# A change to a kernel

A Trainium2 kernel in raw Bass. Each change is traced through the code before it is run; then its result is given, and at the end why.

## The inputs

From the reference program:

~~~python
D_MODEL = 1024
BATCH = 1
SEQ = 128
DEPTH = 2
DEC_BATCH = 1
DEC_SEQ = 256
PAST_LEN = 128
GRID_W = 64
N_ATTN_LAYERS = (DEPTH + 1) // 2
N_HYENA_LAYERS = DEPTH // 2
MLA_HEADS = 8
Q_RANK = 384
KV_RANK = 128
NOPE_DIM = 64
ROPE_DIM = 32
V_DIM = 64
QK_DIM = NOPE_DIM + ROPE_DIM
ROPE_THETA = 10000.0
NA_HEADS = 8
NA_HEAD_DIM = 64
NA_KH = 8
NA_KW = 16
NA_KBW = 2 * NA_KW
NA_WIDTH = NA_HEADS * NA_HEAD_DIM
ATTN_IN = Q_RANK + KV_RANK + ROPE_DIM + 3 * NA_WIDTH
ATTN_OUT = MLA_HEADS * V_DIM + NA_WIDTH
Q_BLOCK = 128
HY_ORDER = 2
HY_BANDS = 8
HY_EMB = 1 + 2 * HY_BANDS
HY_FF = 64
HY_SHORT = 3
HY_TARGET = 1e-2
HY_FAST_DECAY = 0.3
HY_SLOW_DECAY = 1.5
HY_MOD_SHIFT = 0.05
N_GROUPS = 4
EXPERTS_PER_GROUP = 8
N_EXPERTS = N_GROUPS * EXPERTS_PER_GROUP
TOP_K = 2
D_EXPERT = 256
EPS = 1e-6
NEG_INF = -1e30
kernel_name = 'hybrid_mla_natten_hyena_hmoe_step'
~~~

The reference program's inputs, by name, type and shape:

~~~text
x_prompt: float32 [1, 128, 1024]
x_sample: float32 [1, 256, 1024]
cache_mla_ckv: float32 [1, 1, 128, 128]
cache_mla_krope: float32 [1, 1, 128, 32]
cache_na_k: float32 [1, 1, 128, 8, 64]
cache_na_v: float32 [1, 1, 128, 8, 64]
c: float32 [1, 1024]
c_ctx: float32 [1024]
ada_w: float32 [2, 1024, 6144]
ada_b: float32 [2, 6144]
norm_mix: float32 [2, 1024]
norm_ffn: float32 [2, 1024]
attn_w_in: float32 [1, 1024, 2080]
mla_q_norm: float32 [1, 384]
mla_kv_norm: float32 [1, 128]
mla_w_q_up: float32 [1, 384, 768]
mla_w_kv_up: float32 [1, 128, 1024]
mla_q_gain: float32 [1, 96]
mla_k_gain: float32 [1, 96]
na_q_gain: float32 [1, 64]
na_k_gain: float32 [1, 64]
na_rpb: float32 [1, 8, 15, 31]
attn_w_out: float32 [1, 1024, 1024]
hy_w_in: float32 [1, 1024, 3072]
hy_b_in: float32 [1, 3072]
hy_conv_w: float32 [1, 3, 3072]
hy_conv_b: float32 [1, 3072]
hy_filt_w1: float32 [1, 17, 64]
hy_filt_b1: float32 [1, 64]
hy_filt_freq: float32 [1, 2, 64]
hy_filt_w2: float32 [1, 64, 64]
hy_filt_b2: float32 [1, 64]
hy_filt_w3: float32 [1, 64, 4096]
hy_skip: float32 [1, 2, 1024]
hy_w_out: float32 [1, 1024, 1024]
moe_w_group: float32 [2, 1024, 4]
moe_b_group: float32 [2, 4]
moe_w_router: float32 [2, 1024, 32]
moe_b_router: float32 [2, 32]
moe_w_gate: float32 [2, 32, 1024, 256]
moe_w_up: float32 [2, 32, 1024, 256]
moe_w_down: float32 [2, 32, 256, 1024]
~~~

## The kernel

This version passes the check below. Parts that the changes do not touch are left out, as marked.

~~~python
import math
from contextlib import ExitStack
import numpy as np
import concourse.bass as bass
from concourse import mybir
F32 = mybir.dt.float32
I32 = mybir.dt.int32
ALU = mybir.AluOpType
ACT = mybir.ActivationFunctionType
AX = mybir.AxisListType.X
P = 128
D = 1024
KC = D // P
SEQ, DEC = 128, 256
T = (SEQ + DEC) // P
NTOK = T * P
PAST = 128
NH = 8
QR, KVR, NOPE, ROPE, VD = 384, 128, 64, 32, 64
QK = NOPE + ROPE
NAD = 64
NAW = NH * NAD
# ... lines 23 to 25 left out
FF = 64
EMB = 17
NG, EPG = 4, 8
NE = NG * EPG
DE = 256
EPS = 1e-6
NEG = -1e30
M = 32
SLOTS = 2 * NTOK
MAXSTEPS = SLOTS // M + NE
# ... lines 36 to 39 left out
RW = RING + 3 * MSLOT
XO = RING + 4 * ESLOT
HO = XO + T * D
HTO = HO + T * D
MODO = HTO + T * D
# ... lines 45 to 50 stand in the diff
STO = MROWO + 768
# ... lines 52 to 58 stand in the diff
    t[:, 384:416] = np.tile(np.eye(M), (4, 1))
    t[:NE, 416:448] = np.triu(np.ones((NE, NE)), 1)
    t[:NE, 448:480] = np.eye(NE)
    quarter = ROPE // 4
    inv = 10000.0 ** (-np.arange(quarter, dtype=np.float32) / quarter)
    tok = np.arange(DEC)
    for i, pos in enumerate((tok // GRID_W, tok % GRID_W)):
        ang = pos.astype(np.float32)[:, None] * inv[None].astype(np.float32)
        for tile in range(2):
            a = ang[tile * P:(tile + 1) * P]
            for half in range(2):
                o = tile * 64 + i * 16 + half * 8
                t[:, 480 + o:488 + o] = np.cos(a)
# ... lines 72 to 77 stand in the diff
    o = 0
    for n in (DEC, SEQ):
        t = np.arange(n, dtype=np.float64)
        w = math.pi * (2 * t + 1) / (2 * n)
        c, s = np.cos(np.outer(t, w)), -np.sin(np.outer(t, w))
# ... lines 83 to 98 left out
class Signal:
    def __init__(self, sem):
        self.sem, self.count = sem, 0
    def by(self, ins, i):
        assert i == self.count, (i, self.count)
        self.count += 1
        ins.then_inc(self.sem, 1)
    def at(self, eng, i):
        eng.wait_ge(self.sem, i + 1)
class Chain:
    def __init__(self, eng, sem):
        self.eng, self.sem, self.n = eng, sem, 0
    def __call__(self, ins):
        self.n += 1
        ins.then_inc(self.sem, 1)
        self.eng.wait_ge(self.sem, self.n)
def build(nc, a, stage=99):
    ctx = ExitStack()
    with ctx:
# ... lines 118 to 124 stand in the diff
                names[name] = Signal(ctx.enter_context(nc.semaphore(name)))
            return names[name]
        def sem(name):
            return ctx.enter_context(nc.semaphore(name))
        def v(off, *dims):
            n = int(np.prod(dims))
            ap = sb[:, off:off + n]
            if len(dims) == 2:
                return ap.rearrange("p (a b) -> p a b", a=dims[0])
            if len(dims) == 3:
                return ap.rearrange("p (a b c) -> p a b c", a=dims[0], b=dims[1])
            if len(dims) == 4:
                return ap.rearrange("p (a b c d) -> p a b c d", a=dims[0], b=dims[1], c=dims[2])
            return ap
        def bc(ap, n, at=1):
            dims = [list(x) for x in ap.ap]
            dims.insert(at, [0, n])
            return bass.AP(ap.tensor, ap.offset, dims)
        def rows(dram, off, n):
# ... lines 144 to 148 left out
        gate = v(MODO + 4 * D, 2, D)
        tab = v(CONST, TAB)
        ident, upper, ones = tab[:, 0:128], tab[:, 128:256], tab[:, 256:384]
        sel = tab[:, 384:416]
        upE, idE = tab[0:NE, 416:448], tab[0:NE, 448:480]
        first4, first32 = tab[:, 608:612], tab[:, 612:644]
        col = v(COLO, 120)
        cT = v(CTO, KC, 32)
        mrow = v(MROWO, 6, P)
        st = v(STO, 260)
        half_ = st[:, 0:8]
        msq, rstd = st[:, 8:16], st[:, 16:24]
        lat_ms, lat_rs = st[:, 24:40].rearrange("p (t c) -> p t c", c=4), st[:, 40:56].rearrange("p (t c) -> p t c", c=4)
# ... lines 162 to 168 stand in the diff
            o = RING + s * ESLOT
            gu = v(o, 2, KC, DE)
            return gu, v(o + 2 * KC * DE, 2, D)
        QT, KT = v(WORK, NH, NTOK), v(WORK + 3072, NH, NTOK + PAST)
        NQT, NKT = v(WORK + 7168, 4, NTOK), v(WORK + 8704, 4, NTOK + PAST)
        V = v(MODO, 4, D)
        bias = v(RW, 2, NH, ROWS, GRID_W)
        LT = v(RW + 4096, 4, NTOK + PAST)
        NB = v(RW + 6144, 2, NH * QK)
# ... lines 178 to 180 left out
        tmp = v(RW + 8192, 2, 512)
# ... lines 182 to 199 left out
        landed = {}
        for n, k in enumerate(items):
# ... lines 202 to 225 stand in the diff
            owner[b] = freed_by
            place[kind, i] = b
            return ps[:, b, :]
        def close(mm, kind, i):
            sig("psum_" + kind).by(mm, i)
        def read(eng, kind, i):
            sig("psum_" + kind).at(eng, i)
            return ps[:, place[kind, i], :]
# ... lines 234 to 237 left out
        for kind, t in units[:6] + [("nv", t) for t in range(3)] + units[6:]:
# ... lines 239 to 242 left out
        for kind, t in units + [("ck", 3)]:
# ... lines 244 to 254 left out
        def router_off():
            return WORK + 6400
# ... lines 257 to 264 stand in the diff
        logit = v(WORK + 6724, T, 36)
        rw = v(WORK + 6832, 768)
# ... lines 267 to 280 stand in the diff
        H2T = v(WORK + 10768, NTOK)
        VT = v(RW, T, D)
        dft = v(RW + 3072, DFT)
        PF, PM = v(RW + 5632, T, 512), v(RW + 7168, T, 512)
        AB = [v(o, 512) for o in (RW + 8704, RW + 9216, HO + 2560, *(RING + i * MSLOT + 4096 for i in range(3)))]
        TM = v(RW + 9728, 2, 512)
# ... lines 287 to 301 left out
        def _(pe):
            def mm(out, lhsT, rhs, start=True, stop=True):
                return pe.matmul(out, lhsT, rhs, start=start, stop=stop, skip_group_check=True)
# ... lines 305 to 452 left out
            def moe(l):
# ... lines 454 to 460 stand in the diff
                    sig("hT").at(pe, (u * 3 + t) * 2 + 1)
                    for k in range(KC):
                        last = mm(o_logit[:, t * 36:(t + 1) * 36], hT[:, k, t * P:(t + 1) * P], WR[:, k, :], k == 0, k == KC - 1)
                close(last, "logit", l)
                sig("choice").at(pe, l)
                both = v(WORK + 6832 + 480, T, NE)
# ... lines 467 to 481 left out
                for k in range(KC):
                    for j, (c0, c1) in enumerate(((0, 512), (512, SLOTS))):
                        i = (l * KC + k) * 2 + j
                        o = open_(pe, "xs", i, [("xs_a" if j == 0 else "xs_d", l * KC + k)])
# ... lines 486 to 533 stand in the diff
                close(pe.transpose(o[:, 0:120], hrow[0:120, :], ident[0:120, 0:120]), "col", 0)
                pe.wait_ge(in_hy, 16 * 7)
                o = open_(pe, "net", 0, [("net", 0)])
                close(mm(o[0:FF, 0:NTOK], w1[0:EMB, :], zT[0:EMB, :]), "net", 0)
# ... lines 538 to 542 left out
                def turn_channels(ct):
                    sig("cv").at(pe, ct)
                    o = open_(pe, "cvT", ct, [("cvT", ct)])
                    for t in range(T):
                        c0 = 1 if t == 0 else 2 + t * P
# ... lines 548 to 635 left out
            pe.wait_ge(in_const, 16)
# ... lines 637 to 653 left out
        def _(dve):
            link = Chain(dve, sem("dve_chain"))
            def tt(o, p, q, op):
                return dve.tensor_tensor(o, p, q, op)
# ... lines 658 to 665 stand in the diff
                dve.wait_ge(sb_loaded, 32 * (u + 1))
                for g in range(2):
                    link(dve.scalar_tensor_tensor(mod[:, g, 1, :], mod[:, g, 1, :], 1.0, gain, ALU.add, ALU.mult))
# ... lines 669 to 688 left out
            def attention():
# ... lines 690 to 696 left out
                for n, (kind, t) in enumerate(units):
# ... lines 698 to 713 left out
                    if n == 5:
                        dve.wait_ge(out_sem, 16)
# ... lines 716 to 736 left out
                    if t in (1, 2):
# ... lines 738 to 742 left out
                        for half in range(2):
                            dst = rt[:, 1].rearrange("p h (c s e) -> p h c s e", c=2, s=2)[:, :, :, half]
                            src = r.rearrange("p h (c s e) -> p h c s e", c=2, s=2)[:, :, :, 1 - half]
                            sn = sin.rearrange("p (c s e) -> p c s e", c=2, s=2)[:, :, half]
                            ins = tt(dst, src, bc(sn, NH, 1), ALU.mult)
                        link(ins)
                        ins = tt(r, rt[:, 0], rt[:, 1], ALU.add)
# ... lines 750 to 772 left out
                        ada_row(l * 12 + n)
# ... lines 774 to 780 stand in the diff
                sig("logit").at(dve, l)
                G, E = logit[:, :, 0:NG], logit[:, :, NG:36]
                sc = v(WORK + 6832, 48)
# ... lines 784 to 812 left out
                wt = [wtok[:, 0:3], wtok[:, 3:6]]
# ... lines 814 to 817 left out
                o = read(dve, "count", l)
                ci = cc[0:NE, 2 * P:3 * P].bitcast(I32)
                dve.tensor_copy(cc[0:NE, 0:P], o[0:NE, 0:P])
                link(dve.tensor_scalar(ci, o[0:NE, 0:P], float(M - 1), None, ALU.add))
# ... lines 822 to 830 stand in the diff
                pos = v(WORK + 6832 + 576, 12)
                for q, oh in enumerate((oh1, oh2)):
                    link(tt(both, oh, EL, ALU.mult))
                    link(dve.tensor_reduce(pos[:, q * 3:q * 3 + 3], both, AX, ALU.add))
                sig("iota").at(dve, l)
                for t in range(T):
                    link(dve.tensor_scalar(PH[:, t, :], iota, pos[:, t:t + 1], None, ALU.is_equal))
                    ins = dve.scalar_tensor_tensor(PH[:, t, :], iota, pos[:, 3 + t:4 + t], PH[:, t, :], ALU.is_equal, ALU.add)
                    if t == T - 1:
                        sig("onehot").by(ins, l)
# ... lines 841 to 874 stand in the diff
                    norm(2, T - 1)
            def hyena():
                sig("col").by(dve.tensor_copy(col, read(dve, "col", 0)[:, 0:120]), 0)
# ... lines 878 to 882 left out
                for i in range(2):
                    o = read(dve, "net", i)
                    dst, k = f1[0:FF, :], f3[0:FF, :]
                    ins = dve.tensor_scalar(dst, o[0:FF, 0:NTOK], fcol[0:FF, 2 * i:2 * i + 1], fcol[0:FF, 2 * i + 1:2 * i + 2], ALU.add, ALU.mult)
# ... lines 887 to 992 left out
        def _(act):
            link = Chain(act, sem("act_chain"))
            def store(dst, src):
                n_out[0] += 16
                act.dma_start(dst, src).then_inc(out_sem, 16)
# ... lines 998 to 1015 left out
            def attention():
# ... lines 1017 to 1049 left out
                def turned(kind, t):
                    for j in range(2 if kind in "qk" else 1):
# ... lines 1052 to 1054 left out
                        if kind in "qk":
                            dst, o = (QT if kind == "q" else KT)[0:QK, 4 * j:4 * j + 4, ts_], o[0:QK]
                        else:
                            dst = (NQT if kind == "nq" else NKT)[:, :, ts_]
                        sig("uT").by(act.activation(dst, o, ACT.Copy), i)
                square_unit(0)
                for n, (kind, t) in enumerate(units):
                    if n + 1 < len(units):
                        if units[n + 1] == ("q", 0):
# ... lines 1064 to 1066 left out
                            for tt_ in range(4):
                                o = read(act, "latT", tt_).rearrange("p (c t) -> p c t", c=4)
                                c0 = 0 if tt_ < T else 3
# ... lines 1070 to 1074 left out
                turned("ck", 3)
                sig("lat").at(act, 0)
# ... lines 1077 to 1087 stand in the diff
                        n = nkeys(heads[j][1])
                        o = read(act, "PT", j)
# ... lines 1090 to 1108 left out
            def moe(l):
# ... lines 1110 to 1112 left out
                sig("choice").at(act, l)
                sig("gexp").by(act.activation(sc[:, 20:23], sc[:, 20:23], ACT.Exp), l)
# ... lines 1115 to 1170 stand in the diff
                    sig("arg").at(act, i)
                    dst = f2 if i == 0 else H2T
                    sig("sin").by(act.activation(dst[0:FF, 0:NTOK], f1[0:FF, :], ACT.Sin), i)
                sig("col").at(act, 0)
                def channels_out(ct):
                    o = read(act, "cvT", ct)
                    dst = (VT if ct < 8 else X1)[:, :, (ct % 8) * P:(ct % 8 + 1) * P]
# ... lines 1178 to 1187 left out
                for b in range(4):
                    for t in range(T):
                        for dr in range(2):
# ... lines 1191 to 1195 left out
                            src = PF[:, t, :] if dr == 0 else TM[:, t % 2, :]
                            sig("abs").by(act.activation(AB[i % 6], src, ACT.Abs), i)
# ... lines 1198 to 1204 stand in the diff
            sig("cexp").by(act.activation(v(WORK + 16, 2, KC), v(WORK, 2, KC), ACT.Exp, scale=-1.0), 0)
            if stage >= 1:
                for dst, nme, n in ((qn, "mla_q_norm", QR), (kvn, "mla_kv_norm", KVR), (nqg, "na_q_gain", NAD),
                                    (nkg, "na_k_gain", NAD), (qg, "mla_q_gain", QK), (kg, "mla_k_gain", QK)):
                    act.dma_start(dst, rows(a[nme], 0, n)).then_inc(in_gains, 16)
# ... lines 1210 to 1232 left out
            if stage >= 4:
                for t in range(T):
                    sig("xffn").at(act, 3 + t)
                    dst = a["y_prompt"].rearrange("b t d -> (b t) d") if t == 0 else \
                        a["y_sample"].rearrange("b (t p) d -> (b t) p d", p=P)[t - 1]
                    store(dst, x[:, t, :])
            act.wait_ge(out_sem, n_out[0])
        @block.gpsimd
        def _(pool):
            link = Chain(pool, sem("pool_chain"))
# ... lines 1243 to 1246 left out
            def moe(l):
                sig("h").at(pool, (2 * l + 1) * 3 + 2)
                link(pool.iota(iota.bitcast(I32), [[1, SLOTS]], base=0, channel_multiplier=0))
                sig("iota").by(pool.tensor_copy(iota, iota.bitcast(I32)), l)
                sig("iota").at(pool, l)
                link(pool.memset(XS[:, :, SLOTS:800], 0.0))
# ... lines 1253 to 1258 stand in the diff
                    with pool.Fori(0, n) as j:
                        first = nc.s_assert_within(o + j * M, 0, SLOTS,
# ... lines 1261 to 1278 stand in the diff
                    sig("ms").at(pool, u * 3 + t)
                    power(rstd[:, t:t + 1], msq[:, t:t + 1], 1, "rstd", u * 3 + t)
            rms(0)
            if stage >= 1:
# ... lines 1283 to 1285 left out
                for dst, nme in ((cin[:, 0:KVR], "cache_mla_ckv"), (cin[:, KVR:], "cache_mla_krope")):
                    pool.dma_start(dst, a[nme].rearrange("b a t c -> (b a t) c")).then_inc(in_ctx, 16)
# ... lines 1288 to 1311 left out
        def _(sp):
            def load(k):
# ... lines 1314 to 1322 left out
                elif k[0] == "win":
                    c0, w = (0, WIN0) if k[1] == 0 else (WIN0 + NAW * (k[1] - 1), NAW)
                    sp.dma_start(item(n, KC, w), a["attn_w_in"][0].rearrange("(p k) n -> p k n", k=KC)[:, :, c0:c0 + w]).then_inc(s, 16)
# ... lines 1326 to 1335 left out
            def wait_used(eng, k):
# ... lines 1337 to 1348 left out
                elif k[0] == "w3":
                    sig("psum_filt").at(eng, 23)
            def store_mod(l, j):
                c0, n = ((0, 4), (4, 2), (6, 4), (10, 2))[j]
                m0 = l * 12 + c0
# ... lines 1354 to 1391 stand in the diff
            sig("cT").at(sp, 0)
            load_mod(0, 0)
# ... lines 1394 to 1407 left out
            if stage >= 2:
                sig("OT").at(sp, NU // 2 - 1)
                sp.wait_ge(out_sem, 64)
                load_mod(0, 1)
                load_router(0)
                sig("xmix").at(sp, 5)
                load_experts(0)
# ... lines 1415 to 1429 stand in the diff
                sp.dma_start(w1[0:EMB, :], a["hy_filt_w1"][0]).then_inc(in_hy, 16)
                sp.dma_start(w2[0:FF, :], a["hy_filt_w2"][0]).then_inc(in_hy, 16)
                for i, src in enumerate((a["hy_filt_b1"][0], a["hy_filt_freq"][0, 0], a["hy_filt_b2"][0], a["hy_filt_freq"][0, 1])):
                    sp.dma_start(fcol[0:FF, i:i + 1], src.rearrange("(p o) -> p o", o=1)).then_inc(in_hy, 16)
# ... lines 1434 to 1438 left out
                def window(ch):
                    for t in range(T):
                        sp.dma_start(WN[:, t, :], a["win"][t * P:(t + 1) * P, ch * 512:(ch + 1) * 512]).then_inc(in_win, 16)
                    for o in range(2):
                        sp.dma_start(SK[:, o, :], rows(a["hy_skip"], o * D + ch * 512, 512)).then_inc(in_win, 16)
# ... lines 1444 to 1451 left out
            if stage >= 4:
# ... lines 1453 to 1456 left out
                load_experts(1)
# ... lines 1458 to 1464 stand in the diff
    w = rpb[0][:, 7 - 2 * t - half + r, dx]
    return np.ascontiguousarray(w.transpose(1, 2, 3, 0, 4, 5)).reshape(P, 2 * NH * ROWS * GRID_W)
INPUTS = ["x_prompt", "x_sample", "cache_mla_ckv", "cache_mla_krope", "cache_na_k", "cache_na_v", "c", "c_ctx",
# ... lines 1468 to 1487 left out
~~~

## The check

Each version is built for the chip and then run in the instruction-level simulator with its race detector on. The run must end, and the outputs must be finite and agree with the reference within bounds. A version can fail by a data race, a semaphore race, a deadlock, NaN or inf, wrong values, a read of memory that it has not written, or a refusal by the build. The simulator fills memory that was never written with NaN and refuses most reads of bytes that still belong to an earlier tile.

## Change 1, to the kernel above

~~~diff
--- before.py
+++ after.py
@@ -45,6 +45,7 @@
 WORK = MODO + 6 * D
 CONST = WORK + 11200
 TAB = 644
+XTAB = 128
 COLO = CONST + TAB
 CTO = COLO + 120
 MROWO = CTO + 256
@@ -52,7 +53,7 @@
 TOTAL = STO + 260
 DFT = 2560
 def table():
-    t = np.zeros((P, TAB), np.float32)
+    t = np.zeros((P, TAB + XTAB), np.float32)
     t[:, 0:128] = np.eye(P)
     t[:, 128:256] = np.triu(np.ones((P, P)), 1)
     t[:, 256:384] = 1.0
@@ -72,6 +73,10 @@
                 t[:, 512 + o:520 + o] = np.sin(a) * (-1.0 if half == 0 else 1.0)
     t[:, 608:612] = np.arange(NG, 0, -1)
     t[:, 612:644] = np.arange(NE, 0, -1)
+    e = np.arange(NE)
+    t[:NE, 644:676] = (e[:, None] < e[None]) & (e[:, None] % 4 == e[None] % 4)
+    t[:, 676] = np.arange(P) % M
+    t[:, 677:677 + MAXSTEPS + 1] = M * (np.arange(MAXSTEPS + 1) - 1)
     return t
 def dft_table():
     out = np.zeros((P, DFT), np.float32)
@@ -118,7 +123,6 @@
         sb = ctx.enter_context(nc.sbuf_tensor("arena", [P, TOTAL], F32))
         ps = ctx.enter_context(nc.psum_tensor("banks", [P, 8, 512], F32))
         mod_d = nc.dram_tensor("mod_rows", (2, 2, 6 * D), F32).ap()
-        y_d = [nc.dram_tensor(f"expert_rows{l}", ((MAXSTEPS + 1) * M, D), F32).ap() for l in range(2)]
         names = {}
         def sig(name):
             if name not in names:
@@ -162,7 +166,6 @@
         hms, hrs = st[:, 56:72].rearrange("p (b h) -> p b h", b=2), st[:, 72:88].rearrange("p (b h) -> p b h", b=2)
         negmax, rsum = st[:, 88:96], st[:, 96:104]
         wtok = st[:, 104:112]
-        ppos = st[:, 112:120].bitcast(I32)
         def item(n, *dims):
             return v(RING + (n % 3) * MSLOT, *dims)
         def expert(s):
@@ -202,24 +205,23 @@
             loads[n % 3] += 16 * ndma.get(k[0], 1)
             landed[k] = loads[n % 3]
         item_loaded = [sem(f"item_loaded{i}") for i in range(3)]
-        expert_loaded = [sem(f"expert_loaded{i}") for i in range(4)]
-        expert_free = [sem(f"expert_free{i}") for i in range(4)]
-        mod_stored = [sem(f"mod_stored{i}") for i in range(8)]
-        gathered = [sem(f"gathered{i}") for i in range(6)]
+        gu_loaded = [sem(f"gu_loaded{i}") for i in range(4)]
+        down_loaded = [sem(f"down_loaded{i}") for i in range(4)]
+        gu_free = [sem(f"gu_free{i}") for i in range(4)]
+        down_free = [sem(f"down_free{i}") for i in range(4)]
+        mod_stored = [sem(f"mod_stored{i}") for i in range(4)]
         step = {n: [sem(f"{n}{l}") for l in range(2)] for n in (
-            "moe_x", "moe_pg", "moe_g", "moe_pt", "moe_e", "moe_dve", "moe_a", "moe_py", "moe_y")}
-        rows_stored = [[sem(f"rows_stored{l}_{i}") for i in range(5)] for l in range(2)]
+            "moe_x", "moe_pg", "moe_g", "moe_pt", "moe_e", "moe_dve", "moe_a", "moe_py", "moe_y", "moe_share", "moe_move")}
         in_const, in_x, in_c, in_bias, in_gains, in_ctx, in_ctxv = (
             sem(n) for n in ("in_const", "in_x", "in_c", "in_bias", "in_gains", "in_ctx", "in_ctxv"))
         sb_loaded, gate_loaded, gain_loaded, route_loaded = (
             sem(n) for n in ("sb_loaded", "gate_loaded", "gain_loaded", "route_loaded"))
-        rows_filled = sem("rows_filled")
         in_dft, in_win, in_hy, in_rows = (sem(n) for n in ("in_dft", "in_win", "in_hy", "in_rows"))
-        out_sem, pool_out = sem("outputs_stored"), sem("pool_out")
+        out_sem = sem("outputs_stored")
         n_out = [0]
         place, owner, turn = {}, [None] * 8, [0]
-        def open_(pe, kind, i, freed_by):
-            b = turn[0] % 8
+        def open_(pe, kind, i, freed_by, bank=None):
+            b = turn[0] % 8 if bank is None else bank
             turn[0] += 1
             for name, j in owner[b] or ():
                 sig(name).at(pe, j)
@@ -257,8 +259,6 @@
         def steps_of(eng, e):
             return (eng.value_load(tbi[0:1, bass.ds(e, 1)], min_val=1, max_val=MAXPER),
                     eng.value_load(tbi[0:1, bass.ds(e + NE, 1)], min_val=0, max_val=MAXSTEPS))
-        def extra_of(eng, e):
-            return eng.value_load(tbi[0:1, bass.ds(e + 3 * NE, 1)], min_val=0, max_val=MAXSTEPS)
         XS = v(WORK, KC, 800)
         WR = v(WORK + 6400, KC, 36)
         brt = v(WORK + 6688, 36)
@@ -267,14 +267,18 @@
         iota = v(WORK + 7600, 768)
         xcur = v(WORK + 8368, KC, M)
         gsb = v(WORK + 8624, 2, P, 2)
-        ysb = [v(WORK + o, DE) for o in (6832, 7088, 7344, 7600, 7856)]
+        ysb, yprev = v(WORK + 6832, DE), v(WORK + 7088, DE)
+        posr, wr, parts = (v(HTO + 768 * i, 2, NTOK) for i in range(3))
+        share, share_last = v(HTO + 2304, NTOK), v(HTO + 2304 + NTOK, NTOK)
+        diag = v(HTO + 1536, 4, T, P)
         ex, e1, e2 = (v(WORK + 9392 + 64 * i, 2, M) for i in range(3))
         aT = v(WORK + 9584, 2, M)
         tbi = v(WORK + 9840, 128).bitcast(I32)
         cc = v(WORK, 4 * P)
-        pref = v(WORK + 9744, 96)
+        xtab = v(WORK + 9136, XTAB)
+        slot_of_part, first_row = xtab[:, 32:33], xtab[:, 33:33 + MAXSTEPS + 1]
+        pref = v(WORK + 9968, 128)
         PH = v(MODO, T, SLOTS)
-        YG = [v(HO, T, D), v(HTO, T, D)]
         X1, X2T = v(WORK, T, D), v(WORK + 3072, 8, 386)
         KF = v(WORK + 6160, 6, 512)
         Z1 = v(WORK + 9232, T, 512)
@@ -454,7 +458,7 @@
                 u = 2 * l + 1
                 transposes(u, (0,))
                 o_logit = open_(pe, "logit", l, [("logit", l)])
-                pe.wait_ge(route_loaded, 64 * (l + 1))
+                pe.wait_ge(route_loaded, 80 * (l + 1))
                 for t in range(T):
                     if t + 1 < T:
                         transposes(u, (t + 1,))
@@ -486,48 +490,89 @@
                         for t in range(T):
                             last = mm(o[:, 0:c1 - c0], h[:, t, k, :], PH[:, t, c0:c1], t == 0, t == T - 1)
                         close(last, "xs", i)
-                pg, pt, py = (open_(pe, n, l, [("moe_end", l)]) for n in ("pg", "pt", "py"))
+                for r in range(4):
+                    i = l * 4 + r
+                    o = open_(pe, "rows", i, [("posr" if r < 2 else "wr", l * 2 + r % 2)])
+                    sig("diag").at(pe, i)
+                    for t in range(T):
+                        last = mm(o[:, t * P:(t + 1) * P], ones, diag[:, r, t, :])
+                    close(last, "rows", i)
+                first = turn[0]
+                acc = []
+                for i in range(6):
+                    t, hf = i // 2, i % 2
+                    acc.append((("acc", l * 6 + i), [("xffn", l * 3 + t)], (first + 2 + i) % 8))
+                pg, pt = (open_(pe, n, l, [("moe_end", l)], (first + i) % 8) for i, n in enumerate(("pg", "pt")))
+                py = pt[:, P:P + DE]
                 s_ = {k: q[l] for k, q in step.items()}
                 pe.sem_inc(s_["moe_pg"], 1)
-                def down_product(g, down):
-                    pe.wait_ge(s_["moe_a"], g)
-                    pe.wait_ge(s_["moe_y"], g)
-                    for f in range(2):
-                        for q in range(4):
-                            last = mm(py[32 * q:32 * q + 32, 0:DE], aT[:, f, :], down[:, f, q * DE:(q + 1) * DE], f == 0, f == 1)
-                    last.then_inc(s_["moe_py"], 1)
-                def hidden(g, slot, before):
+                pe.sem_inc(s_["moe_pt"], 1)
+                def hidden(g, slot):
                     gu = expert(slot)[0]
                     pe.wait_ge(s_["moe_x"], g + 1)
                     for k in range(KC):
                         c = slice(32 * (k % 4), 32 * (k % 4) + 32)
                         last = mm(pg[c, :].rearrange("p (i n) -> p i n", i=2), xcur[:, k, :], gu[:, :, k, :], k < 4, k >= 4)
                     last.then_inc(s_["moe_pg"], 1)
-                    if before is not None:
-                        down_product(g, expert(before)[1])
+                def down_product(g, slot):
+                    down = expert(slot)[1]
+                    pe.wait_ge(s_["moe_a"], g)
+                    for f in range(2):
+                        for q in range(4):
+                            last = mm(py[32 * q:32 * q + 32, :], aT[:, f, :], down[:, f, q * DE:(q + 1) * DE], f == 0, f == 1)
+                    last.then_inc(s_["moe_py"], 1)
+                def shared_out(shares, rows_, start):
+                    for i in range(T):
+                        for q in range(4):
+                            t, hf = (i + q % 2) % T, q // 2
+                            o = ps[:, place["acc", l * 6 + t * 2 + hf], (q % 2) * DE:(q % 2 + 1) * DE]
+                            last = mm(o, shares[32 * q:32 * q + 32, t * P:(t + 1) * P], rows_[32 * q:32 * q + 32, :], start, False)
+                    return last
                 def summed(g):
                     pe.wait_ge(s_["moe_g"], g + 1)
+                    pe.wait_ge(s_["moe_y"], g + 1)
                     for c in range(4):
                         last = mm(pt[:, c * M:(c + 1) * M], gsb[:, c // 2, :, c % 2], sel)
                     last.then_inc(s_["moe_pt"], 1)
+                def one_step(g, slot, before):
+                    hidden(g, slot)
+                    down_product(g, before)
+                    pe.wait_ge(s_["moe_share"], g)
+                    pe.wait_ge(s_["moe_move"], g + 1)
+                    shared_out(share, yprev, False)
+                    summed(g)
                 def four_experts(r, first):
                     n, b = steps_of(pe, r * 4)
                     for s in range(4):
-                        pe.wait_ge(expert_loaded[s], (r + 1) * 48 + l * 48 * (NE // 4))
-                        hidden(b, s, None if first and s == 0 else (s - 1) % 4)
+                        pe.wait_ge(gu_loaded[s], (r + 1) * 32 + l * 32 * (NE // 4))
+                        if first and s == 0:
+                            hidden(b, s)
+                            for k, freed_by, bank in acc:
+                                open_(pe, *k, freed_by, bank)
+                            sig("zeroed").at(pe, l)
+                            shared_out(share, ysb, True)
+                            summed(b)
+                        else:
+                            one_step(b, s, (s - 1) % 4)
                         following = steps_of(pe, r * 4 + s + 1) if s < 3 else None
-                        summed(b)
+                        pe.wait_ge(down_loaded[s], (r + 1) * 16 + l * 16 * (NE // 4))
                         with pe.If_ne(pe.to_reg(n), 1):
                             with pe.Fori(1, n) as j:
-                                hidden(b + j, s, s)
-                                summed(b + j)
+                                one_step(b + j, s, s)
                         if s < 3:
                             n, b = following
                 four_experts(0, True)
                 with pe.Fori(1, NE // 4) as r:
                     four_experts(r, False)
                 n, b = steps_of(pe, NE - 1)
-                down_product(n + b, expert(3)[1])
+                g = n + b
+                down_product(g, 3)
+                pe.wait_ge(s_["moe_share"], g)
+                pe.wait_ge(s_["moe_move"], g + 1)
+                shared_out(share, yprev, False)
+                sig("share_last").at(pe, l)
+                pe.wait_ge(s_["moe_y"], g + 1)
+                sig("shared").by(shared_out(share_last, ysb, False), l)
             def hyena():
                 pe.wait_ge(in_rows, 80)
                 o = open_(pe, "col", 0, [("col", 0)])
@@ -658,8 +703,8 @@
             def ada_row(m):
                 o = read(dve, "ada", m)
                 if m >= 6:
-                    g = [0, 0, 0, 0, 1, 1, 2, 2, 2, 2, 3, 3][(m - 6) % 12] + 4 * ((m - 6) // 12)
-                    dve.wait_ge(mod_stored[g], 64)
+                    g = [0, 0, 0, 0, 1, 1, 2, 2, 2, 2, 3, 3][(m - 6) % 12]
+                    dve.wait_ge(mod_stored[g], 64 * ((m - 6) // 12 + 1))
                 sig("ada_row").by(dve.tensor_copy(mrow[:, m % 6, :], o[:, 0:P]), m)
             def scales(u):
                 dve.wait_ge(gain_loaded, 16 * (u + 1))
@@ -774,7 +819,7 @@
             def moe(l):
                 both = v(WORK + 6832 + 480, T, NE)
                 o = read(dve, "logit", l)
-                dve.wait_ge(route_loaded, 64 * (l + 1))
+                dve.wait_ge(route_loaded, 80 * (l + 1))
                 ov = o[:, 0:108].rearrange("p (t c) -> p t c", t=T)
                 ins = tt(logit, ov, bc(brt, T, 1), ALU.add)
                 sig("logit").by(ins, l)
@@ -822,9 +867,8 @@
                 link(dve.tensor_scalar(ci, ci, int(math.log2(M)), None, ALU.logical_shift_right))
                 sig("count").by(dve.tensor_scalar(cc[0:NE, P:2 * P], ci, 1.0, None, ALU.max), l)
                 o = read(dve, "pref", l)
-                link(dve.tensor_copy(pref, o[:, 0:96]))
-                dve.scalar_tensor_tensor(tbi[:, 96:128], pref[:, 32:64], -float(NE), first32, ALU.add, ALU.add)
-                sig("pref").by(dve.tensor_copy(tbi[:, 0:96], pref), l)
+                link(dve.tensor_copy(pref[:, 0:96], o[:, 0:96]))
+                sig("pref").by(dve.tensor_copy(tbi[:, 0:96], pref[:, 0:96]), l)
                 o = read(dve, "rank", l)
                 rv = o[:, 0:T * NE].rearrange("p (t e) -> p t e", t=T)
                 link(tt(EL, rv, bc(pref[:, 64:96], T, 1), ALU.add))
@@ -841,34 +885,61 @@
                 link(dve.scalar_tensor_tensor(EL, bc(pref[:, 32:64], T, 1), float(M), rv, ALU.mult, ALU.add))
                 for q, oh in enumerate((oh1, oh2)):
                     link(tt(both, oh, EL, ALU.mult))
-                    link(dve.tensor_reduce(pos[:, 6 + q * 3:9 + q * 3], both, AX, ALU.add))
-                sig("pos").by(dve.tensor_scalar(ppos[:, 0:6], pos[:, 6:12], float(M), None, ALU.add), l)
+                    ins = dve.tensor_reduce(pos[:, 6 + q * 3:9 + q * 3], both, AX, ALU.add)
+                    if q == 0:
+                        link(ins)
+                sig("pos").by(ins, l)
+                sig("pos").at(dve, l)
+                for r, c in enumerate((pos[:, 6:9], pos[:, 9:12], wt[0], wt[1])):
+                    for t in range(T):
+                        ins = dve.tensor_scalar(diag[:, r, t, :], ident, c[:, t:t + 1], None, ALU.mult)
+                    sig("diag").by(ins, l * 4 + r)
                 for k in range(KC):
                     o = read(dve, "xs", (l * KC + k) * 2 + 1)
                     sig("xs_d").by(dve.tensor_copy(XS[:, k, 512:SLOTS], o[:, 0:SLOTS - 512]), l * KC + k)
+                for r in range(2):
+                    sig("posr").by(dve.tensor_scalar(posr[:, r, :], read(dve, "rows", l * 4 + r)[:, 0:NTOK], slot_of_part, None,
+                                                     ALU.subtract), l * 2 + r)
+                dve.memset(yprev, 0.0)
+                link(dve.memset(ysb, 0.0))
+                sig("posr").at(dve, l * 2 + 1)
+                sig("wr").at(dve, l * 2 + 1)
+                sig("zeroed").by(dve.memset(share, 0.0), l)
                 pt = ps[:, place["pt", l], :]
                 s_ = {k: q[l] for k, q in step.items()}
                 ptv = pt[:, 0:4 * M].rearrange("p (u f m) -> p u f m", u=2, f=2)
+                def shares(g):
+                    c = nc.s_assert_within(g, 0, MAXSTEPS, skip_runtime_bounds_check_because="a step is one of MAXSTEPS")
+                    return dve.scalar_tensor_tensor(parts, posr, first_row[:, bass.ds(c, 1)], wr, ALU.is_equal, ALU.mult)
                 with dve.Fori(0, NE) as e:
                     n, b = steps_of(dve, e)
                     with dve.Fori(0, n) as j:
-                        dve.wait_ge(s_["moe_e"], b + j + 1)
+                        g = b + j
+                        dve.wait_ge(s_["moe_e"], g + 1)
                         dve.tensor_scalar(e1, ex, 1.0, None, ALU.add).then_inc(s_["moe_dve"], 1)
-                        dve.wait_ge(s_["moe_dve"], (b + j) * 3 + 1)
+                        dve.wait_ge(s_["moe_dve"], g * 4 + 1)
                         dve.reciprocal(e2, e1).then_inc(s_["moe_dve"], 1)
-                        dve.wait_ge(s_["moe_dve"], (b + j) * 3 + 2)
+                        dve.wait_ge(s_["moe_dve"], g * 4 + 2)
                         tt(e1, ptv[:, 0], e2, ALU.mult).then_inc(s_["moe_dve"], 1)
-                        dve.wait_ge(s_["moe_dve"], (b + j) * 3 + 3)
+                        dve.wait_ge(s_["moe_dve"], g * 4 + 3)
                         tt(aT, ptv[:, 1], e1, ALU.mult).then_inc(s_["moe_a"], 1)
+                        shares(g).then_inc(s_["moe_dve"], 1)
+                        dve.wait_ge(s_["moe_dve"], g * 4 + 4)
+                        tt(share, parts[:, 0, :], parts[:, 1, :], ALU.add).then_inc(s_["moe_share"], 1)
+                n, b = steps_of(dve, NE - 1)
+                link(shares(n + b))
+                sig("share_last").by(tt(share_last, parts[:, 0, :], parts[:, 1, :], ALU.add), l)
                 if l == 0:
                     scales(2)
                 dve.wait_ge(gate_loaded, 32 * (2 * l + 2))
+                sig("shared").at(dve, l)
                 for t in range(T):
-                    sig("weighted").at(dve, l * 3 + t)
-                    y1, y2 = YG[0][:, t, :], YG[1][:, t, :]
-                    link(dve.scalar_tensor_tensor(y1, y2, wtok[:, 3 + t:4 + t], y1, ALU.mult, ALU.add))
-                    link(tt(y1, y1, gate[:, min(t, 1), :], ALU.mult))
-                    sig("xffn").by(tt(x[:, t, :], x[:, t, :], y1, ALU.add), l * 3 + t)
+                    for hf in range(2):
+                        o = ps[:, place["acc", l * 6 + t * 2 + hf], :]
+                        c = slice(hf * 512, (hf + 1) * 512)
+                        link(tt(tmp[:, hf, :], o, gate[:, min(t, 1), c], ALU.mult))
+                        ins = tt(x[:, t, c], x[:, t, c], tmp[:, hf, :], ALU.add)
+                    sig("xffn").by(ins, l * 3 + t)
                     if l == 0 and t >= 1:
                         norm(2, t - 1)
                 if l == 0:
@@ -1077,11 +1148,6 @@
                 store(a["new_mla_ckv"].rearrange("b a t c -> (b a t) c"), lat[:, 0, QR:QR + KVR])
                 store(a["new_mla_krope"].rearrange("b a t c -> (b a t) c"), lat[:, 0, QR + KVR:WIN0])
                 store(a["new_na_v"].rearrange("b a t h d -> (b a t) (h d)"), V[:, 0, NAW:])
-                spare = a["x_sample"].rearrange("b t d -> (b t) d")
-                for l in range(2):
-                    for r0, n in ((0, M), (NE + 1, 256), (NE + 9, 256), (NE + 17, 256)):
-                        r0 = r0 * M
-                        act.dma_start(y_d[l][r0:r0 + n, :], spare[0:n, :]).then_inc(rows_filled, 16)
                 for i in range(NU + 2):
                     if 1 <= i <= NU:
                         j = i - 1
@@ -1115,56 +1181,47 @@
                 for k in range(KC):
                     o = read(act, "xs", (l * KC + k) * 2)
                     sig("xs_a").by(act.activation(XS[:, k, 0:512], o, ACT.Copy), l * KC + k)
-                pg, pt, py = (ps[:, place[n, l], :] for n in ("pg", "pt", "py"))
+                for r in range(2):
+                    sig("wr").by(act.activation(wr[:, r, :], read(act, "rows", l * 4 + 2 + r)[:, 0:NTOK], ACT.Copy), l * 2 + r)
+                pg, pt = (ps[:, place[n, l], :] for n in ("pg", "pt"))
+                py = pt[:, P:P + DE]
                 s_ = {k: q[l] for k, q in step.items()}
                 sig("pref").at(act, l)
                 act.sem_inc(s_["moe_y"], 1)
-                stored = rows_stored[l]
-                act.wait_ge(rows_filled, 128)
-                act.sem_inc(stored[0], 16)
-                act.sem_inc(stored[4], 16)
-                sig("pos").at(act, l)
-                def rows_out(g, buf, uses):
-                    if uses is not None:
-                        act.wait_ge(stored[buf], uses * 16)
+                sig("zeroed").at(act, l)
+                def rows_out(g, last_of):
                     act.wait_ge(s_["moe_py"], g)
-                    act.activation(ysb[buf], py[:, 0:DE], ACT.Copy).then_inc(s_["moe_y"], 1)
-                    act.wait_ge(s_["moe_y"], g + 1)
-                    row = nc.s_assert_within(g * M, 0, MAXSTEPS * M,
-                                             skip_runtime_bounds_check_because="a step is one of MAXSTEPS")
-                    act.dma_start(y_d[l][bass.ds(row, M), :].rearrange("s (q c) -> q s c", q=4), ysb[buf])\
-                       .then_inc(stored[buf], 16)
+                    if last_of is not None:
+                        act.sem_inc(down_free[last_of], 1)
+                    act.wait_ge(s_["moe_move"], g + 1)
+                    act.activation(ysb, py, ACT.Copy).then_inc(s_["moe_y"], 1)
                 def gates(g):
                     act.wait_ge(s_["moe_pg"], g + 2)
                     act.activation(gsb.rearrange("p i q f -> p (i q f)"), pg, ACT.Copy).then_inc(s_["moe_g"], 1)
-                    act.wait_ge(s_["moe_pt"], g + 1)
+                def sigmoid(g):
+                    act.wait_ge(s_["moe_pt"], g + 2)
                     act.activation(ex, pt[:, 0:2 * M].rearrange("p (f m) -> p f m", f=2), ACT.Exp, scale=-1.0).then_inc(s_["moe_e"], 1)
                 def four_experts(r, first):
                     n, b = steps_of(act, r * 4)
                     for s in range(4):
                         gates(b)
                         if not (first and s == 0):
-                            act.wait_ge(s_["moe_py"], b)
-                            act.sem_inc(expert_free[(s - 1) % 4], 1)
-                            rows_out(b, s, r if s == 0 or not first else None)
+                            rows_out(b, (s - 1) % 4)
+                        sigmoid(b)
                         following = steps_of(act, r * 4 + s + 1) if s < 3 else None
                         with act.If_ne(act.to_reg(n), 1):
-                            x0 = extra_of(act, r * 4 + s)
                             with act.Fori(1, n) as j:
                                 gates(b + j)
-                                rows_out(b + j, 4, x0 + j)
+                                rows_out(b + j, None)
+                                sigmoid(b + j)
+                        act.sem_inc(gu_free[s], 1)
                         if s < 3:
                             n, b = following
                 four_experts(0, True)
                 with act.Fori(1, NE // 4) as r:
                     four_experts(r, False)
                 n, b = steps_of(act, NE - 1)
-                rows_out(n + b, 0, NE // 4)
-                act.sem_inc(expert_free[3], 1)
-                for t in range(T):
-                    act.wait_ge(gathered[l * 3 + t], 32)
-                    y1 = YG[0][:, t, :]
-                    sig("weighted").by(act.activation(y1, y1, ACT.Copy, scale=wtok[:, t:t + 1]), l * 3 + t)
+                rows_out(n + b, 3)
                 act.activation(ex, ex, ACT.Copy).then_inc(sig("moe_end").sem, 1)
             def hyena():
                 for i in range(2):
@@ -1198,7 +1255,7 @@
             for g, n in enumerate(("c_ctx", "c")):
                 src = a[n] if g == 0 else a[n].rearrange("b d -> (b d)")
                 act.dma_start(v(WORK, 2, KC)[:, g, :], src.rearrange("(p k) -> p k", k=KC)).then_inc(in_c, 16)
-            act.dma_start(tab, a["tab"]).then_inc(in_const, 16)
+            act.dma_start(tab, a["tab"][:, 0:TAB]).then_inc(in_const, 16)
             act.dma_start(x[:, 0, :], a["x_prompt"].rearrange("b t d -> (b t) d")).then_inc(in_x, 16)
             act.dma_start(x[:, 1:3, :], a["x_sample"].rearrange("b (t p) d -> p (b t) d", p=P)).then_inc(in_x, 16)
             act.wait_ge(in_c, 32)
@@ -1253,6 +1310,10 @@
                 sig("xs_a").at(pool, (l + 1) * KC - 1)
                 sig("xs_d").at(pool, (l + 1) * KC - 1)
                 s_ = {k: q[l] for k, q in step.items()}
+                sig("zeroed").at(pool, l)
+                def moved():
+                    two = [ap.rearrange("p (a b) -> p a b", a=2) for ap in (yprev, ysb)]
+                    return pool.tensor_tensor(*two, bc(ones, 2), ALU.mult)
                 with pool.Fori(0, NE) as e:
                     n, b = steps_of(pool, e)
                     o = pool.value_load(tbi[0:1, bass.ds(e + 2 * NE, 1)], min_val=0, max_val=SLOTS)
@@ -1261,18 +1322,11 @@
                                                    skip_runtime_bounds_check_because="a step starts at a slot of its expert")
                         pool.wait_ge(s_["moe_pg"], b + j + 1)
                         pool.tensor_copy(xcur, XS[:, :, bass.ds(first, M)]).then_inc(s_["moe_x"], 1)
-                n, _ = steps_of(pool, NE - 1)
-                sig("pos").at(pool, l)
-                pool.wait_ge(rows_stored[l][0], (NE // 4 + 1) * 16)
-                for i in range(1, 4):
-                    pool.wait_ge(rows_stored[l][i], NE // 4 * 16)
-                pool.wait_ge(rows_stored[l][4], (extra_of(pool, NE - 1) + n) * 16)
-                link(pool.tensor_tensor(half_, half_, ones[:, 0:8], ALU.mult))
-                for t in range(T):
-                    for q in range(2):
-                        pool.indirect_dma_start(YG[q][:, t, :], None, y_d[l],
-                                                bass.IndirectOffsetOnAxis(ap=ppos[:, q * 3 + t:q * 3 + t + 1], axis=0))\
-                            .then_inc(gathered[l * 3 + t], 16)
+                        pool.wait_ge(s_["moe_pt"], b + j + 1)
+                        moved().then_inc(s_["moe_move"], 1)
+                n, b = steps_of(pool, NE - 1)
+                pool.wait_ge(s_["moe_pt"], b + n + 1)
+                moved().then_inc(s_["moe_move"], 1)
             link(pool.memset(half_, -0.5))
             def rms(u):
                 for t in range(T):
@@ -1354,38 +1408,44 @@
                 sig("ada_row").at(sp, m0 + n - 1)
                 dst = mod_d[l].rearrange("r (c g x) -> g r c x", c=12, g=4)
                 for g in range(4):
-                    sp.dma_start(dst[g, :, c0:c0 + n, :], mrow[32 * g:32 * g + 2, m0 % 6:m0 % 6 + n, :]).then_inc(mod_stored[l * 4 + j], 16)
+                    sp.dma_start(dst[g, :, c0:c0 + n, :], mrow[32 * g:32 * g + 2, m0 % 6:m0 % 6 + n, :]).then_inc(mod_stored[j], 16)
             def load_mod(l, sub):
                 u = 2 * l + sub
-                sp.wait_ge(mod_stored[l * 4 + 2 * sub], 64)
+                sp.wait_ge(mod_stored[2 * sub], 64 if (l, sub) == (0, 0) else 128)
                 for g in range(2):
                     sp.dma_start(v(MODO + g * 2 * D, 2 * D), rows(mod_d, (l * 2 + g) * 6 * D + sub * 3 * D, 2 * D)).then_inc(sb_loaded, 16)
                 src = a["norm_mix"] if sub == 0 else a["norm_ffn"]
                 sp.dma_start(gain, rows(src, l * D, D)).then_inc(gain_loaded, 16)
             def load_gate(l, sub):
-                sp.wait_ge(mod_stored[l * 4 + 2 * sub + 1], 64)
+                sp.wait_ge(mod_stored[2 * sub + 1], 64 if (l, sub) == (0, 0) else 128)
                 for g in range(2):
                     sp.dma_start(gate[:, g, :], rows(mod_d, (l * 2 + g) * 6 * D + sub * 3 * D + 2 * D, D)).then_inc(gate_loaded, 16)
             def load_experts(l):
-                def one(s, e):
+                def one(s, e, uses):
                     gu, down = expert(s)
-                    for w, dst, k in ((a["moe_w_gate"], gu[:, 0], KC), (a["moe_w_up"], gu[:, 1], KC), (a["moe_w_down"], down, 2)):
-                        src = w[l, bass.ds(e, 1)].rearrange("o (p k) n -> p (o k) n", k=k)
-                        sp.dma_start(dst, src).then_inc(expert_loaded[s], 16)
+                    if uses is not None:
+                        sp.wait_ge(gu_free[s], uses)
+                    for w, dst in ((a["moe_w_gate"], gu[:, 0]), (a["moe_w_up"], gu[:, 1])):
+                        src = w[l, bass.ds(e, 1)].rearrange("o (p k) n -> p (o k) n", k=KC)
+                        sp.dma_start(dst, src).then_inc(gu_loaded[s], 16)
+                    if uses is not None:
+                        sp.wait_ge(down_free[s], uses)
+                    src = a["moe_w_down"][l, bass.ds(e, 1)].rearrange("o (p k) n -> p (o k) n", k=2)
+                    sp.dma_start(down, src).then_inc(down_loaded[s], 16)
                 for s in range(4):
-                    one(s, s)
+                    one(s, s, None)
                 if l == 0:
                     sig("psum_xs").at(sp, 2 * KC - 1)
                     load_mod(1, 0)
                 with sp.Fori(1, NE // 4) as r:
                     for s in range(4):
-                        sp.wait_ge(expert_free[s], r + l * (NE // 4))
-                        one(s, r * 4 + s)
+                        one(s, r * 4 + s, r + l * (NE // 4))
             def load_router(l):
                 sp.dma_start(WR[:, :, 0:NG], a["moe_w_group"][l].rearrange("(p k) n -> p k n", k=KC)).then_inc(route_loaded, 16)
                 sp.dma_start(WR[:, :, NG:36], a["moe_w_router"][l].rearrange("(p k) n -> p k n", k=KC)).then_inc(route_loaded, 16)
                 sp.dma_start(brt[:, 0:NG], rows(a["moe_b_group"], l * NG, NG)).then_inc(route_loaded, 16)
                 sp.dma_start(brt[:, NG:36], rows(a["moe_b_router"], l * NE, NE)).then_inc(route_loaded, 16)
+                sp.dma_start(xtab, a["tab"][:, TAB:TAB + XTAB]).then_inc(route_loaded, 16)
             for k in items0[:5]:
                 load(k)
             store_mod(0, 0)
@@ -1415,15 +1475,13 @@
                 load_gate(0, 1)
             if stage >= 3:
                 for i, k in enumerate(items1[:3]):
-                    sp.wait_ge(expert_free[i], NE // 4)
+                    sp.wait_ge(down_free[i], NE // 4)
                     load(k)
-                sp.wait_ge(expert_free[3], NE // 4)
+                sp.wait_ge(down_free[3], NE // 4)
                 for c, (nme, n) in enumerate((("hy_b_in", 24), ("hy_conv_b", 24))):
                     sp.dma_start(hrow[24 * c:24 * c + 24, :], a[nme].rearrange("o (c p) -> (o c) p", p=P)).then_inc(in_rows, 16)
                 for tap in range(3):
                     sp.dma_start(hrow[48 + 24 * tap:72 + 24 * tap, :], a["hy_conv_w"][0, tap].rearrange("(c p) -> c p", p=P)).then_inc(in_rows, 16)
-                for t in range(T):
-                    sp.wait_ge(gathered[t], 32)
                 sp.dma_start(dft, a["dft"]).then_inc(in_dft, 16)
                 sig("h").at(sp, 8)
                 sp.dma_start(zT[0:EMB, :], a["zt"]).then_inc(in_hy, 16)
@@ -1458,7 +1516,7 @@
                 load_gate(1, 1)
             else:
                 for s in mod_stored:
-                    sp.wait_ge(s, 64)
+                    sp.wait_ge(s, 128)
 def bias_windows(rpb):
     half, q, t, r, c = np.ix_(range(2), range(GRID_W), range(2), range(ROWS), range(GRID_W))
     dx = np.clip(c - q + 15, 0, RPB_X - 1)
~~~

### Trace

1. Hunks in order.
 - `table` gains 128 columns; `y_d` and `ppos` go.
 - Expert semaphores split into `gu_*` and `down_*`; `mod_stored` shrinks from 8 to 4; `open_` takes a bank.
 - New SBUF views: `ysb`, `yprev`, `posr`, `wr`, `parts`, `share`, `share_last`, `diag`, `xtab`; `pref` moves.
 - PE: `rows` matmuls, six `acc` banks, `py` inside the `pt` bank, `shared_out`.
 - DVE: diag, posr, shares, final gate from PSUM. ACT: `wr`, `ysb` only. Pool: `moved`, no gathers.
 - SP: split expert loads, `xtab` load, `gathered` waits removed, thresholds 64/128.

2. SBUF intervals. `gsb` is WORK+8624..9136, `xtab` 9136..9264, `ex` starts at 9392. `tbi` is 9840..9968, `pref` 9968..10096. In HTO: `posr` 0..768, `wr` 768..1536, `parts` 1536..2304, `share` 2304..2688, `share_last` 2688..3072, with `diag` over 1536..3072. HTO holds T*D = 3072, so all fit.

3. Can `share` overwrite `diag` while PE reads it? The memset follows `sig("posr").at(dve, l * 2 + 1)` and `sig("wr").at(dve, l * 2 + 1)`. The second `wr` follows the read of rows 3, so all four `rows` groups have completed. Closed. `diag` itself overwrites `hT`, whose last matmuls feed the logits that DVE has already read.

4. `xtab` on its first load lies over `NKT` (8704..10752). `load_router(0)` follows `OT` and `load_mod(0, 1)`, which overwrites all of `V`, the neighbourhood values included. That placement requires attention to be over, so `NKT` is dead too. For l=1 the range crosses the end of `KF` and the start of `Z1`; the waits before that call are left out.

5. Table indices: file column 676 is `xtab[32]`, and 677 is `xtab[33]`. MAXSTEPS = 24+32 = 56, so `first_row` has 57 columns, 33..89. The index `n+b` is at most 56. `first_row[0]` is -32 while `posr` is at least -31, so `shares(0)` gives zero. `route_loaded` has five DMAs per layer, which is 80.

6. PSUM banks, with F = `turn[0]` after `rows`: pg is F, pt F+1, acc F+2..F+7. Eight distinct banks. The last four acc banks belonged to `rows`, and `open_` waits on their posr/wr. DVE and ACT make those before needing any hidden product, so no cycle. `turn` ends at F+8, so later opens find `moe_end`, then `xffn`, as owners.

7. `py` shares pt's bank. `down_product(g)` waits `moe_a >= g`, after DVE's last read of `ptv` and ACT's read for `ex`. `summed(g)` waits `moe_y >= g+1`, after ACT read `py`. The start flags of `summed` clear bits only after `py` is complete and read. No bank overlap between engines follows.

8. `shared_out(..., True)` starts two groups of columns in each bank, and the second clears the first's written bits, as the Trainium skill's PSUM page warns. Does a partial sum vanish? `share` and `ysb` are zero then, so both halves hold zero; the next matmul overwrites zero or adds to zero. The result is equal. Closed.

9. Can different row tiles meet in one acc bank? For i=0, q=1 writes bank (t1, hf0); for i=1, q=0 writes that bank three matmuls later. The tensor page gives start offsets near 4 ns for row tiles, and the PSUM page says such meetings collide on silicon. The staggering keeps adjacent instructions apart but not provably these. Each address always gets the same q, and matmuls complete in program order, so no address is unordered. This remains a bank risk if the detector times row tiles.

10. Pipeline, g=0: `moe_pg` 1, `moe_pt` 1, `moe_y` 1. Pool copies xcur, then moves with `moe_pt >= 1`; move becomes 1. PE runs hidden, zeroes acc, `summed(0)` makes pt 2. ACT's sigmoid waits 2. DVE makes aT and share(0).
 g=1: `down_product(1)` yields step 0. PE waits share 1, move 2, and adds zero shares. ACT writes ysb = step 0 after move 2; `moe_y` becomes 2; `summed(1)`.
 g=2: `moved` puts step 0 in `yprev`; `share` from `shares(1)` uses first_row[1] = 0, which is step 0. They agree.
 End G=n+b: `yprev` is step G-2 with `shares(G-1)`; `share_last` uses first_row[G] and `ysb` holds G-1. Every step is summed once. The last Pool wait is G+1, and pt reaches G+1.

11. Reuse: DVE writes `share` at g only after `moe_e`, which follows `summed(g)`, after PE read it. Pool writes `yprev` after `summed(g-1)`; ACT writes `ysb` after the move. `moe_dve` increments four per step, matching waits 4g+1..4g+4. After the last loop trip `shares(n + b)` rewrites `parts` just after `tt(share, ...)` read it. This is write-after-read on one engine with no wait between; the vector page's stale-data warning concerns read-after-write. The later `tmp` reuse is write-after-read too, but there a `link` wait stands between.

12. Layout: `ysb` partition 32q+m holds columns q*DE; output bank hf=q//2 at (q%2)*DE is column q*DE. `posr` subtracts p % 32. Correct. `bc(ones, 2)` is 2×128, matching `moved`, and all its operands are SBUF, legal for Pool.

13. Expert loads: gu 32 and down 16 per use. `gu_free` comes after `moe_pg`, `down_free` after `moe_py`. Each slot gets 8 per layer, slot 3's last from the final `rows_out`. SP waits r + 8l. The final waits of 8 before hyena loads match. `down_free` also shows the gu reads of its own slot finished, since PE is in order.

14. `mod_stored`: can a layer 1 store help meet 64? `ada_row(10)` waits `mod_stored[1] >= 64` before `ada_row(16)` exists, and store (1,1) needs row 17. m=18 waits for 128 on index 0. Increments of two layers cannot mix. That layer 1 rows precede `load_mod(0, 1)` lies in left-out lines.

15. `tmp` at RW+8192 overlies slot 3, whose reads ended before `shared`; `dft` is RW+3072..5632, clear of it. The place of `hrow` is left out. Removing the `gathered` wait leaves `dft` guarded by `down_free[3]`.

16. Weighing: counts, banks and data alignment agree. The riskiest new access is `shared_out` into banks shared by row tiles, closed for addresses by PE's in-order completion and `t, hf = (i + q % 2) % T, q // 2`; next are the hidden l=1 `xtab` load and `hrow` overlaps. The forecast is a pass, with a data race the likeliest alternative.

Verdict before the run: it passes the check (chance of passing: 70 in 100).

### Result

The version failed with a data race.

~~~text
PsumBankConflict: PSUM bank conflict (core 0): PE WRITE(banks) and the earlier PE WRITE(banks) both use PSUM bank 4, partitions 0-31, and nothing orders them: the earlier instruction is PE instruction #1581 and engine PE is only synchronized with PE instructions through #1571. PSUM collision: two Tensor Engine matmuls from different row tiles (stationary operands at SBUF partitions 32 and 0, tiling mode 32x128) write the same PSUM bank quadrant (partitions 0-127 and 0-127) without ordering. The PE array runs different row tiles of one tiling mode concurrently; on trn2 this is NRT error 1004 (PSUM_COLLISION) at 4 or more fp32 columns per matmul and silently wrong sums at 1-2 columns.
Prior Instruction I-2094 :  PE Matmult out=[dt.float32@banks_set+2304:[[4096, 128], [1, 256]]] in=[dt.float32@arena_set+1748656:[[53184, 32], [1, 256]], dt.float32@arena_set+1735040:[[53184, 32], [1, 128]]] start_tensor_calc=True stop_tensor_calc=False tile_size=(32, 128) tile_position=(32, 0) 
Current Instruction I-2097 :  PE Matmult out=[dt.float32@banks_set+2048:[[4096, 128], [1, 256]]] in=[dt.float32@arena_set+46768:[[53184, 32], [1, 256]], dt.float32@arena_set+33152:[[53184, 32], [1, 128]]] start_tensor_calc=True stop_tensor_calc=False tile_size=(32, 128) tile_position=(0, 0) 
~~~

## Trying a fix

Step 9 names the fault: `shared_out` sends row tile 32 (i=0, q=1), then row tile 0 (i=1, q=0), into bank 4. Completion order by address does not order the bank. Even and odd q need a completed wait between them, also across the two closing calls.

~~~diff
--- before.py
+++ after.py
@@ -212,5 +212,5 @@
         mod_stored = [sem(f"mod_stored{i}") for i in range(4)]
         step = {n: [sem(f"{n}{l}") for l in range(2)] for n in (
-            "moe_x", "moe_pg", "moe_g", "moe_pt", "moe_e", "moe_dve", "moe_a", "moe_py", "moe_y", "moe_share", "moe_move")}
+            "moe_x", "moe_pg", "moe_g", "moe_pt", "moe_e", "moe_dve", "moe_a", "moe_py", "moe_y", "moe_share", "moe_move", "moe_split")}
         in_const, in_x, in_c, in_bias, in_gains, in_ctx, in_ctxv = (
             sem(n) for n in ("in_const", "in_x", "in_c", "in_bias", "in_gains", "in_ctx", "in_ctxv"))
@@ -522,10 +522,14 @@
                             last = mm(py[32 * q:32 * q + 32, :], aT[:, f, :], down[:, f, q * DE:(q + 1) * DE], f == 0, f == 1)
                     last.then_inc(s_["moe_py"], 1)
-                def shared_out(shares, rows_, start):
-                    for i in range(T):
-                        for q in range(4):
-                            t, hf = (i + q % 2) % T, q // 2
-                            o = ps[:, place["acc", l * 6 + t * 2 + hf], (q % 2) * DE:(q % 2 + 1) * DE]
-                            last = mm(o, shares[32 * q:32 * q + 32, t * P:(t + 1) * P], rows_[32 * q:32 * q + 32, :], start, False)
+                def shared_out(g, shares, rows_, start, order=(0, 1)):
+                    for phase, odd in enumerate(order):
+                        if phase == 1:
+                            last.then_inc(s_["moe_split"], 1)
+                            pe.wait_ge(s_["moe_split"], g + 1)
+                        for t in range(T):
+                            for hf in range(2):
+                                q = 2 * hf + odd
+                                o = ps[:, place["acc", l * 6 + t * 2 + hf], odd * DE:(odd + 1) * DE]
+                                last = mm(o, shares[32 * q:32 * q + 32, t * P:(t + 1) * P], rows_[32 * q:32 * q + 32, :], start, False)
                     return last
                 def summed(g):
@@ -540,5 +544,5 @@
                     pe.wait_ge(s_["moe_share"], g)
                     pe.wait_ge(s_["moe_move"], g + 1)
-                    shared_out(share, yprev, False)
+                    shared_out(g, share, yprev, False)
                     summed(g)
                 def four_experts(r, first):
@@ -551,5 +555,5 @@
                                 open_(pe, *k, freed_by, bank)
                             sig("zeroed").at(pe, l)
-                            shared_out(share, ysb, True)
+                            shared_out(b, share, ysb, True)
                             summed(b)
                         else:
@@ -570,8 +574,8 @@
                 pe.wait_ge(s_["moe_share"], g)
                 pe.wait_ge(s_["moe_move"], g + 1)
-                shared_out(share, yprev, False)
+                shared_out(g, share, yprev, False)
                 sig("share_last").at(pe, l)
                 pe.wait_ge(s_["moe_y"], g + 1)
-                sig("shared").by(shared_out(share_last, ysb, False), l)
+                sig("shared").by(shared_out(g + 1, share_last, ysb, False, (1, 0)), l)
             def hyena():
                 pe.wait_ge(in_rows, 80)
~~~

Within a phase each bank sees one row tile, and `moe_split` separates the phases. Calls for successive steps are ordered through `moe_pt`, `moe_e` and `moe_a`; the closing call starts with the odd tiles that the call before it ended with. Counts run g+1, then g+2 at the end. Two semaphores are added where the change removed more. The main risk is a race that the first fault hid, such as the second `xtab` load. A pass is likelier. Chance of passing: 77 in 100.

The patched version failed with a data race.

~~~text
RaceCondition: Single-core race (core 0)
WRITE(arena) without proper synchronization with prior op WRITE(arena) which is Pool instruction #63, but this WRITE is only synchronized with Pool instructions through #62.
Prior Instruction I-9162 :  PL TensorTensor wait:S[moe_pt0]>=R[Pool_tmp_9147] out=[dt.float32@arena_set+47024:[[53184, 128], [1, 256]]] in=[dt.float32@arena_set+46768:[[53184, 128], [1, 256]], dt.float32@arena_set+51392:[[53184, 128], [0, 2], [1, 128]]] op=AluOpType.mult  update:S[moe_move0]++1
Current Instruction I-9162 :  PL TensorTensor wait:S[moe_pt0]>=R[Pool_tmp_9147] out=[dt.float32@arena_set+47024:[[53184, 128], [1, 256]]] in=[dt.float32@arena_set+46768:[[53184, 128], [1, 256]], dt.float32@arena_set+51392:[[53184, 128], [0, 2], [1, 128]]] op=AluOpType.mult  update:S[moe_move0]++1
~~~

### A second try, on top of the first

The bank fault is gone, and another one that it hid now shows: Pool instruction #63 and a later trip of the same I-9162 both write `yprev` unordered, with Pool synchronized only through #62. `moved` for step g waits for `moe_pt` g+1, which `summed(g-1)` posts. For g-1 of 1 or more, `one_step` has first waited for `moe_move` g, so the previous move is covered. The first step's branch calls `summed(b)` without that wait, so `moved` of step 1 is not ordered behind `moved` of step 0. The change's branch must supply the missing `moe_move` wait, which keeps the existing chain for every step. A similar gap stands after the DVE loop: `shares(n + b)` overwrites `parts` with no wait for the last `tt(share, ...)` that reads it; `moe_share` supplies one.

~~~diff
--- before.py
+++ after.py
@@ -555,4 +555,5 @@
                                 open_(pe, *k, freed_by, bank)
                             sig("zeroed").at(pe, l)
+                            pe.wait_ge(s_["moe_move"], b + 1)
                             shared_out(b, share, ysb, True)
                             summed(b)
@@ -932,4 +933,5 @@
                         tt(share, parts[:, 0, :], parts[:, 1, :], ALU.add).then_inc(s_["moe_share"], 1)
                 n, b = steps_of(dve, NE - 1)
+                dve.wait_ge(s_["moe_share"], n + b)
                 link(shares(n + b))
                 sig("share_last").by(tt(share_last, parts[:, 0, :], parts[:, 1, :], ALU.add), l)
~~~

`moved` of step 0 needs only the initial `moe_pt`, `zeroed` and the first `xcur` copy, so PE's new wait cannot deadlock. `moved` of step 1 then follows it through `summed(0)`. `moe_share` reaches exactly n+b before the DVE wait needs it. The step recurrences for `ysb`, `share` and `gsb` recount as ordered. What remains is the tail and the overlaps that rest on left-out lines, chiefly layer 1's `xtab` load. Chance of passing: 72 in 100.

The patched version passed the check.

The run confirms both patches together; no run tested either wait of the last patch alone, and the patched version was not run on a chip. The split cures the bank fault, and PE's `moe_move` wait orders the first two moves. The split also keeps even and odd row tiles of different banks apart, which the bank rule does not ask. The DVE `moe_share` wait closes the "similar gap", a write after a read on one engine that step 11 left without one; no message showed it.

## Why change 1 failed

The deciding rule is in the Trainium skill's PSUM page: different row tiles may not access one PSUM bank at the same time, and software must order them. Disjoint columns do not help.

A chip is exposed too. The skill measured error 1004 at four or more fp32 columns per matmul, and these write 256. Whether this staggered pair overlaps in time was not run.

The second fault has its own rule: the check wants two writes of one buffer ordered even on one engine, PE's matmuls apart. The second `moved` waited for a count that `summed(0)` posted, and PE had not waited for the first `moved` before it posted that count. Here the values did not depend on it: `ysb` is still zero for both moves, since ACT first rewrites it after `moe_move` reaches 2.

The passing kernel before the change had neither `shared_out` nor `moved`.

The trace in hindsight. Step 9 went wrong. It named the exact pair, then reasoned "matmuls complete in program order, so no address is unordered". The hazard is judged by bank and quadrant, not by address, and completion order does not keep two row tiles from being active together.

The printed slices `shares[32 * q:32 * q + 32, ...]` fix four row tiles, and the loop has no wait. The PSUM page's rule on row tiles, which step 9 partly cited, was enough to settle it.

Step 9 did leave "a bank risk" open, but step 16 repeated the error by calling the access "closed for addresses" and forecasting a pass. Step 6 is right about which banks are used and who frees them, and step 7 concludes only about overlap between engines, so neither covers two row tiles of one engine. No step asked whether the final `share` and `share_last` calls were ordered. The waits there were on `share_last` and `moe_y`, and `moe_y` follows the earlier `moe_py`, so neither covered the first call's writes.

Step 11 has "Pool writes `yprev` after `summed(g-1)`", which by itself orders Pool behind PE's reads but not behind Pool's own previous write; in the later steps PE's `moe_move` wait before `summed` orders that too. For the first step, step 10 lists "zeroes acc, `summed(0)` makes pt 2" with no wait on the move between, and that was enough to find the second fault. The patched version adds that wait.

To carry over. When a change slices a matmul's contraction into 32-partition row tiles, list the bank and quadrant each row tile writes, and require a completion wait or an explicit drain between different row tiles of one tiling mode in the same one, even for disjoint columns. Then check, for each wait that a peeled first step leaves out, whether the order it gives in the later steps is also needed after the first and made in another way.
